# A change to a kernel

A Trainium2 kernel in raw Bass for eight cores. Each change is traced through the code before it is run; then its result is given, and at the end why.

## The inputs

From the reference program:

~~~python
D_MODEL = 1024
BATCH = 1
SEQ = 1024
DEPTH = 1
DEC_BATCH = 1
DEC_SEQ = 64
PAST_LEN = 1024
CHUNK = 64
HEAD_DIM = 64
N_HEADS = (D_MODEL // 2) // HEAD_DIM
ATT_DIM = N_HEADS * HEAD_DIM
CONV_DIM = D_MODEL // 2
CONV_W = 3
MIX_DIM = ATT_DIM + CONV_DIM
IN_DIM = 4 * ATT_DIM + N_HEADS + 4 * CONV_DIM
SPLIT_POINTS = (ATT_DIM, 2 * ATT_DIM, 3 * ATT_DIM, 4 * ATT_DIM, 4 * ATT_DIM + N_HEADS,
                4 * ATT_DIM + N_HEADS + CONV_DIM, 4 * ATT_DIM + N_HEADS + 2 * CONV_DIM,
                4 * ATT_DIM + N_HEADS + 3 * CONV_DIM)
Q_BLOCK = 128
ATTN_SCALE = HEAD_DIM ** -0.5
EPS = 1e-6
NEG = -1e30
kernel_name = "fox_shortconv_parallel_hybrid_step"
_drawn_inputs = setup_inputs
def setup_inputs(seed: int = 0) -> dict:
    key = jax.random.key(seed)
    ks = jax.random.split(key, 16)
    f32 = jnp.float32
    x_prompt = jax.random.normal(ks[0], (BATCH, SEQ, D_MODEL), f32)
    x_sample = jax.random.normal(ks[1], (DEC_BATCH, DEC_SEQ, D_MODEL), f32)
    cache_k = jax.random.normal(ks[2], (DEPTH, DEC_BATCH, PAST_LEN, N_HEADS, HEAD_DIM), f32)
    cache_v = jax.random.normal(ks[3], (DEPTH, DEC_BATCH, PAST_LEN, N_HEADS, HEAD_DIM), f32)
    cache_logf = jax.nn.log_sigmoid(3.0 + jax.random.normal(ks[4], (DEPTH, DEC_BATCH, PAST_LEN, N_HEADS), f32))
    state_conv = 0.5 * jax.random.normal(ks[5], (DEPTH, DEC_BATCH, CONV_W - 1, CONV_DIM), f32)
    norm_g = 1.0 + 0.01 * jax.random.normal(ks[6], (DEPTH, D_MODEL), f32)
    w_in = jax.random.normal(ks[7], (DEPTH, D_MODEL, IN_DIM), f32) * D_MODEL ** -0.5
    b_f = jax.random.uniform(ks[8], (DEPTH, N_HEADS), f32, minval=1.0, maxval=6.0)
    q_norm_g = 1.0 + 0.01 * jax.random.normal(ks[9], (DEPTH, HEAD_DIM), f32)
    k_norm_g = 1.0 + 0.01 * jax.random.normal(ks[10], (DEPTH, HEAD_DIM), f32)
    conv_w = jax.random.normal(ks[11], (DEPTH, CONV_W, CONV_DIM), f32) * CONV_W ** -0.5
    att_out_g = 1.0 + 0.01 * jax.random.normal(ks[12], (DEPTH, ATT_DIM), f32)
    conv_out_g = 1.0 + 0.01 * jax.random.normal(ks[13], (DEPTH, CONV_DIM), f32)
    w_out = jax.random.normal(ks[14], (DEPTH, MIX_DIM, D_MODEL), f32) * (0.5 * MIX_DIM ** -0.5)
    return {"x_prompt": x_prompt, "x_sample": x_sample, "cache_k": cache_k, "cache_v": cache_v,
            "cache_logf": cache_logf, "state_conv": state_conv, "norm_g": norm_g, "w_in": w_in,
            "b_f": b_f, "q_norm_g": q_norm_g, "k_norm_g": k_norm_g, "conv_w": conv_w,
            "att_out_g": att_out_g, "conv_out_g": conv_out_g, "w_out": w_out}
def setup_inputs(seed=0):
    import zlib
    import numpy as np
    out = dict(_drawn_inputs(seed))
    spreads = {}
    factors = {'cache_logf': 27.115,
     'state_conv': 9.285,
     'norm_g': 3.817,
     'q_norm_g': 8.0,
     'k_norm_g': 5.107,
     'att_out_g': 64.0,
     'conv_out_g': 64.0}
    for name, (base, spread) in spreads.items():
        noise = np.random.default_rng([zlib.crc32(name.encode()), seed]).standard_normal(out[name].shape)
        drawn = base * np.exp(spread * noise) if base else spread * noise
        out[name] = __import__('jax').numpy.asarray(drawn.astype(out[name].dtype))
    for name, factor in factors.items():
        out[name] = (out[name] * factor).astype(out[name].dtype)
    return out
~~~

## The kernel

This version passes the check below. Parts that the changes do not touch are left out, as marked.

~~~python
from contextlib import ExitStack
import concourse.bass as bass
from concourse import mybir
ALU = mybir.AluOpType
ACT = mybir.ActivationFunctionType
AX = mybir.AxisListType.X
F32 = mybir.dt.float32
F32R = mybir.dt.float32r
BF16 = mybir.dt.bfloat16
NCORES = 8
P = 128
DM = 1024
KD = DM // P
NH = 8
HD = 64
AD = NH * HD
CD = 512
CJ = CD // P
SEQ = 1024
NS = 64
QS = 10
PAST = 1024
PB = SEQ // P
OWN = PB - 1
NT = PB
NEW = PB
NB = 2 * PB + 1
EPS = 1e-6
HALO = 2
YC = P + QS
UC = P + HALO + QS
OC = HALO + UC
S0 = P
KVF = 2 * AD + NH
CHUNKS = [(0, 320), (320, 640), (640, KVF)]
K_A, K_B = 320, 192
V_B = 128
V_C = AD - V_B
NOWN = 24
KINDS = [("q", j) for j in range(CJ)] + [(k, j) for j in range(CJ) for k in "ChB"] + [("g", j) for j in range(CJ)] + [
    ("a", j) for j in range(CJ)]
NOUT = DM // P
OUT_ITEMS = [("z", 0), ("z", 1), ("z", 2), ("z", 3), ("a", 0), ("a", 1), ("a", 2), ("a", 3)]
SMALL = {}
for _name, _n in (("gx", KD), ("gq", 1), ("gk", 1), ("gk_row", HD), ("ga_g", CJ), ("gc_g", CJ), ("tap", CJ * 3), ("past", CJ * 2),
                  ("b_bc", NH), ("vis", NB), ("bias", NB)):
    SMALL[_name] = (sum(n for _, n in SMALL.values()), _n)
NSMALL = sum(n for _, n in SMALL.values())
TILES = list(range(PB))
XK = 2
W_FIRST = CHUNKS[0][1]
HALVES = [(slice(0, HD), slice(HD, P)), (slice(HD, P), slice(0, HD))]
WARM = 12
QUAD = 32
MASKS = P + NS + P
K_NEW_IN = 6
RAW = 3
SLOTS = RAW + 4
def build(nc, x_tiles, x_rows, x_own, w_kvf, w_blocks, small, squares, masks, cached_kt, cached_v,
          cached_lf, y_t, k_own, v_own, lf_own, k_new, v_new, lf_new, last_u):
    ctx = ExitStack()
    with ctx:
        LIMIT = 229368
        def region(first, end=LIMIT):
            spot = [first]
            def put(name, shape, dt):
                size = 2 if dt == BF16 else 4
                for n in shape[1:]:
                    size *= n
                t = nc.alloc_sbuf_tensor_at(name, shape, dt, offset=spot[0])
                spot[0] += (size + 31) // 32 * 32
                assert spot[0] <= end, (name, spot[0], end)
                return t
            return put, spot
        put, spot = region(16512)
        squares_f = put("squares_f", [P, 2 * P], F32)
        ident, upto_f = squares_f[:, 0:P], squares_f[:, P:2 * P]
        ident_b = put("ident_b", [P, P], BF16)
        future_b = put("future_b", [P, P], BF16)
# ... lines 80 to 85 left out
        small_f = put("small_f", [P, NSMALL], F32)
        gx, gq, gk, gk_row, ga_g, gc_g, tap, past, b_bc, vis, bias = (small_f[:, c0:c0 + n] for c0, n in SMALL.values())
        tap = tap.rearrange("p (j n) -> p j n", j=CJ)
        past = past.rearrange("p (j n) -> p j n", j=CJ)
# ... lines 90 to 105 left out
        neg_max = put("neg_max", [P, NH + 1], F32)
        den = put("den", [P, NH + 1], F32)
        rden = put("rden", [P, NH + 1], F32)
        ho = put("ho", [P, KD, OC], F32)
        r_own = put("r_own", [P, OC], F32)
# ... lines 111 to 115 left out
        gates, _ = region(own_at, spot[0])
# ... lines 117 to 124 left out
        conv, _ = region(conv_at, spot[0])
# ... lines 126 to 144 left out
        early, _ = region(ring_at + KD * P * 4, spot[0])
        xr1 = early("xr1", [P, KD * P], F32)
        xo = early("xo", [P, KD, OC], F32)
        first = spot[0]
        put, spot = region(first)
        x_at = first + 2 * KD * KVF * 4
        w_hi = put("w_hi", [P, KD, KVF], F32R)
        w_lo = put("w_lo", [P, KD, KVF], F32R)
        xh = put("xh", [P, 2, KD * 2 * P], F32R)
        xr0 = put("xr0", [P, KD * P], F32)
        xt = put("xt", [P, DM], F32)
        k_out = k_sq
        put, spot = region(first)
        cv = put("cv", [P, PB, AD], F32)
        sel = put("sel", [P, NH, P], F32R)
        neg_ct = put("neg_ct", [P, NB * P], F32R)
        sums_at = spot[0]
        total = put("total", [P, NB, NH], F32)
        before = put("before", [P, NB, NH], F32)
        neg_c = put("neg_c", [P, NB, NH], F32)
        neg_c2 = put("neg_c2", [P, NB, NH, 2], F32)
        p_s = put("p_s", [P, PAST + NS], F32)
        sums_end = spot[0]
        pt_s = put("pt_s", [P, PB + 1, P], F32)
        prob = put("prob", [P, 2, SEQ], F32)
        pt = put("pt", [P, 2, PB, 2, P], F32)
        assert spot[0] <= x_at + KD * 2 * P * 4
        o_s = put("o_s", [P, P], F32)
        att_t = put("att_t", [P, CJ, YC], F32)
        a_inv = put("a_inv", [P, YC], F32)
        att_g = put("att_g", [P, CJ, YC], F32)
        assert spot[0] <= x_at + KD * 2 * P * 4
        put, spot = region(x_at + KD * 2 * P * 4)
        ckt = put("ckt", [P, CJ, PAST], F32)
        y_out = put("y_out", [P, NOUT, YC], F32)
        put, _ = region(sums_at, sums_end)
        y_sum = put("y_sum", [P, 3, YC], F32)
        ps = ctx.enter_context(nc.psum_tensor("ps", [P, 8, 512], F32))
        sem = lambda name: ctx.enter_context(nc.semaphore(name))
        consts_loaded = sem("consts_loaded")
        small_loaded = sem("small_loaded")
        x_first_loaded = [sem("x_first_loaded_0"), sem("x_first_loaded_1")]
        x_loaded = [sem("x_loaded_0"), sem("x_loaded_1")]
        xt_loaded = sem("xt_loaded")
        xo_loaded = sem("xo_loaded")
        raw_loaded = [sem(f"raw_loaded_{i}") for i in range(RAW)]
        block_loaded = [sem(f"block_loaded_{i}") for i in range(SLOTS)]
        cache_k_loaded = [sem("cache_k_loaded_0"), sem("cache_k_loaded_1")]
        cache_v_loaded = sem("cache_v_loaded")
        cache_lf_loaded = sem("cache_lf_loaded")
        residual_loaded = sem("residual_loaded")
        k_stored = sem("k_stored")
        v_stored = sem("v_stored")
        lf_stored = sem("lf_stored")
        u_stored = sem("u_stored")
        y_stored = sem("y_stored")
        consts_made = sem("consts_made")
        pads_made = sem("pads_made")
        dve_chain = sem("dve_chain")
# ... lines 204 to 231 left out
        block_made = sem("block_made")
        block_taken = sem("block_taken")
        q_squared = sem("q_squared")
        q_summed = sem("q_summed")
        q_rooted = sem("q_rooted")
        q_scaled = sem("q_scaled")
        q_high_made = sem("q_high_made")
        q_ready = sem("q_ready")
        u_kept = sem("u_kept")
        z_squared = sem("z_squared")
        z_summed = sem("z_summed")
        z_rooted = sem("z_rooted")
        z_normed = sem("z_normed")
        gates_made = sem("gates_made")
        z_gated = sem("z_gated")
        f_step = sem("f_step")
        lf_made = sem("lf_made")
        sums_made = sem("sums_made")
        neg_c_made = sem("neg_c_made")
        sel_made = sem("sel_made")
        c_turned = sem("c_turned")
        c_cleared = sem("c_cleared")
        c_taken_act = sem("c_taken_act")
        c_taken_dve = sem("c_taken_dve")
        scored = sem("scored")
        max_made = sem("max_made")
        exp_made = sem("exp_made")
        p_scaled = sem("p_scaled")
        p_turned = sem("p_turned")
        p_taken_dve = sem("p_taken_dve")
        p_taken_act = sem("p_taken_act")
        sample_den_made = sem("sample_den_made")
        sample_p_taken = sem("sample_p_taken")
        sample_weighed = sem("sample_weighed")
        o_taken = sem("o_taken")
        o_turned = sem("o_turned")
        sample_put = sem("sample_put")
        weighed = sem("weighed")
        att_put = sem("att_put")
        a_squared = sem("a_squared")
        a_summed = sem("a_summed")
        a_rooted = sem("a_rooted")
        att_gated = sem("att_gated")
        out_z_made = sem("out_z_made")
        out_z_put = sem("out_z_put")
        out_a_made = sem("out_a_made")
        y_normed = sem("y_normed")
        y_last_made = sem("y_last_made")
        y_made = sem("y_made")
        LAST = NT - 1
        def chunk_bank(p, c):
            return 3 + c if p == 1 else c
        CHUNK_ORDER = [(0, 1, 2)] * LAST + [(2, 0, 1)]
        def chunks_made(p, c):
            return 3 * p + CHUNK_ORDER[p].index(c) + 1
        OWN_AT = {1: [0, 1], **{p: list(range(3 * p - 4, 3 * p - 1)) for p in range(2, LAST)}, LAST: list(range(17, NOWN))}
        def own_bank(b):
            return 6 + b if b < 2 else 3 + b % 2
        def slot(b):
            return (b + RAW) % SLOTS
        def block(b):
            i = slot(b)
            return w_raw[:, i, 0:KD * P] if i < RAW else ring[:, i - RAW, :]
        def out_block(branch, n):
            return NOWN + OUT_ITEMS.index((branch, n // 2))
        def block_ready(b):
            return block_loaded[slot(b)], 16 * ((b + RAW) // SLOTS + (slot(b) >= RAW))
        def block_used(b):
            if b < NOWN:
                return block_made, b + 1
            branch, m = OUT_ITEMS[b - NOWN]
            return (out_z_made if branch == "z" else out_a_made), 2 * m + 2
        def own_cols(kind):
            return slice(0, OC) if kind in "Ch" else slice(HALO, HALO + YC)
        def score_bank(i):
            return 3 if i % 2 else 0
        Z_BANKS = [2, 2, 2, 2, 0, 1, 2, 3]
        A_BANKS = [0, 1, 2, 3, 4, 5, 0, 1]
        def x_view(p):
            return xh[:, 1 - p % 2, :].rearrange("p (k s n) -> p k s n", s=2, n=P)
        def x_raw(p):
            return (xr1 if p == 1 else xr0)[:, :].rearrange("p (k n) -> p k n", n=P)
        C_GROUPS = [(8, 12, 0, False), (12, 16, 1, True), (16, 17, 2, False), (0, 4, 0, True), (4, 8, 1, True)]
        S_BANK = 5
        def c_taken(g):
            dve = C_GROUPS[g][3]
            return (c_taken_dve if dve else c_taken_act), sum(C_GROUPS[n][3] == dve for n in range(g + 1))
# ... lines 319 to 321 left out
            def load_x(p):
                t = TILES[p]
                if p >= 2:
                    sp.wait_ge(x_low_made, p if p > 2 else 1)
                sp.dma_start(x_raw(p), x_tiles[t]).then_inc(x_loaded[p % 2], 16)
            def load_x_part(p, k0, k1, loaded):
                sp.dma_start(x_raw(p)[:, k0:k1, :], x_tiles[TILES[p]][:, k0:k1, :]).then_inc(loaded, 16)
            def load_xt(p):
                t = TILES[p]
                if p:
                    sp.wait_ge(x_squared, p)
                sp.dma_start(xt[:, :], x_rows[t * P:(t + 1) * P, :]).then_inc(xt_loaded, 16)
            def load_w(k):
                if k >= RAW:
                    sp.wait_ge(w_low_made, k - RAW + 1)
                sp.dma_start(w_raw[:, k % RAW, :], w_kvf[:, k, :]).then_inc(raw_loaded[k % RAW], 16)
            def load_block(b):
                i = slot(b)
                if b >= SLOTS:
                    sp.wait_ge(*block_used(b - SLOTS))
                elif i < RAW:
                    sp.wait_ge(w_low_made, KD)
                elif i == RAW + 1:
                    sp.wait_ge(x_low_made, 2)
                elif i > RAW + 1:
                    sp.wait_ge(own_normed, 1)
                sp.dma_start(block(b), w_blocks[b]).then_inc(block_loaded[i], 16)
# ... lines 349 to 422 left out
        def _(act):
            def x_high(p):
                act.wait_ge(x_loaded[p % 2], 16 * (p // 2 + 1))
                if p >= 2:
                    act.wait_ge(chunk_made, 3 * (p - 1))
                k0 = XK if p < 2 else 0
                act.copy(x_view(p)[:, k0:KD, 0, :], x_raw(p)[:, k0:KD, :]).then_inc(x_high_made, 1)
            def x_first(p):
                act.wait_ge(x_first_loaded[p], 16)
                act.copy(x_view(p)[:, 0:XK, 0, :], x_raw(p)[:, 0:XK, :]).then_inc(x_first_high, 1)
            def w_high(k, c0=0, c1=KVF):
                act.wait_ge(raw_loaded[k % RAW], 16 * (k // RAW + 1))
                act.activation(w_hi[:, k, c0:c1], w_raw[:, k % RAW, c0:c1], ACT.Copy, scale=gx[:, k:k + 1]).then_inc(
                    w_high_made if c1 == KVF else w_first_high, 1)
            def tok(p):
                t = TILES[p]
                act.wait_ge(xt_loaded, 16 * (p + 1))
                act.activation(xt[:, :], xt[:, :], ACT.Square, accum_out=x_ss[:, t:t + 1]).then_inc(x_squared, 1)
                act.wait_ge(x_squared, p + 1)
                act.activation(x_rms[:, t:t + 1], x_ss[:, t:t + 1], ACT.Sqrt, scale=1.0 / DM, bias=eps_c[:, :]).then_inc(x_rooted, 1)
            def chunk_ready(p, c):
                act.wait_ge(chunk_made, chunks_made(p, c))
            def chunk_view(p, c):
                c0, c1 = CHUNKS[c]
                return ps[:, chunk_bank(p, c), 0:c1 - c0]
            def square_a(p):
                chunk_ready(p, 0)
                if p:
                    act.wait_ge(k_summed, p)
                act.activation(k_sq[:, 0:K_A], chunk_view(p, 0), ACT.Square)
            def square_b(p):
                t = TILES[p]
                bank = chunk_view(p, 1)
                chunk_ready(p, 1)
                act.activation(k_sq[:, K_A:AD], bank[:, 0:K_B], ACT.Square).then_inc(k_squared, 1)
                act.wait_ge(x_inverted, p + 1)
                if t == K_NEW_IN:
                    act.wait_ge(k_stored, 16)
                act.activation(v_sb[:, t, 0:V_B], bank[:, K_B:K_B + V_B], ACT.Copy, scale=x_inv[:, t:t + 1])
            def k_root(p):
                t = TILES[p]
                act.wait_ge(k_summed, p + 1)
                act.wait_ge(x_inverted, p + 1)
                act.activation(k_rms[:, t, :], k_ss[:, t, :], ACT.Sqrt, scale=1.0 / HD, bias=k_eps[:, t:t + 1]).then_inc(k_rooted, 1)
            def take_vf(p):
                t = TILES[p]
                bank = chunk_view(p, 2)
                chunk_ready(p, 2)
                act.wait_ge(x_inverted, p + 1)
                act.activation(v_sb[:, t, V_B:AD], bank[:, 0:V_C], ACT.Copy, scale=x_inv[:, t:t + 1])
                act.activation(fx[:, t, :], bank[:, V_C:V_C + NH], ACT.Copy, scale=x_inv[:, t:t + 1]).then_inc(vf_taken, 1)
            def kt_high(p):
                t = TILES[p]
                act.wait_ge(k_turned, p + 1)
                bank = ps[:, 5, :].rearrange("p (j n) -> p j n", j=CJ)
                if p == 0:
                    act.activation(kt_new[:, :, :], bank[:, :, 0:NS], ACT.Copy, scale=gk[:, :])
                for odd, (r, _) in enumerate(HALVES):
                    ins = act.copy(kt[r, odd:NH:2, t * P:(t + 1) * P], bank[r])
                ins.then_inc(kt_high_made, 1)
# ... lines 483 to 514 left out
            for p in range(2, LAST):
# ... lines 516 to 518 left out
                if p == 4:
                    act.wait_ge(q_summed, 2)
                    for n in range(2):
                        act.activation(q_sq[:, 2 * n:2 * n + 2, :], ps[:, 6 + n, 0:2 * YC].rearrange("p (j n) -> p j n", n=YC), ACT.Sqrt,
                                       scale=1.0 / HD, bias=eps_c[:, :]).then_inc(q_rooted, 1)
                if p == 2:
                    kt_high(0)
# ... lines 526 to 559 left out
            def take_c(g):
                s0, s1, bank, dve = C_GROUPS[g]
                if not dve:
                    act.wait_ge(c_turned, g + 1)
                    act.wait_ge(c_cleared, 1)
                    act.copy(neg_ct[0:2 * NH, s0 * P:s1 * P], ps[0:2 * NH, bank, 0:(s1 - s0) * P]).then_inc(c_taken_act, 1)
            def soft_sample():
                act.wait_ge(max_made, 1)
                act.activation(p_s[:, :], ps[:, S_BANK:S_BANK + 3, :].rearrange("p b n -> p (b n)")[:, 0:PAST + NS], ACT.Exp,
                               bias=neg_max[:, NH:NH + 1], accum_out=den[:, NH:NH + 1]).then_inc(exp_made, 1)
            def soft(i):
                act.wait_ge(max_made, i + 2)
                if i >= 2:
                    act.wait_ge(p_turned, 2 * i)
                s = score_bank(i)
                act.activation(prob[:, i % 2, :], ps[:, s:s + 2, :].rearrange("p b n -> p (b n)"), ACT.Exp,
                               bias=neg_max[:, i:i + 1], accum_out=den[:, i:i + 1]).then_inc(exp_made, 1)
            def p_second(i):
                act.wait_ge(p_turned, 2 * i + 4)
                if i >= 4:
                    act.wait_ge(weighed, i // 2 - 1)
                act.copy(pt[:, i // 2 % 2, CJ:PB, i % 2, :], ps[:, 6, :].rearrange("p (b n) -> p b n", n=P)).then_inc(p_taken_act, 1)
            def att_high(j):
                act.wait_ge(att_put, j + 1)
                act.activation(a_sq[:, j, :], att_t[:, j, :], ACT.Square).then_inc(a_squared, 1)
            for g in (0, 2):
                take_c(g)
# ... lines 587 to 596 left out
            for i in range(2, NH):
                soft(i)
                if i == 2:
                    act.wait_ge(sample_weighed, 1)
                    act.wait_ge(sample_den_made, 1)
                    act.activation(o_s[:, :], ps[:, 2, 0:P], ACT.Copy, scale=rden[:, NH:NH + 1]).then_inc(o_taken, 1)
                p_second(i - 1)
                if i == 5:
# ... lines 605 to 614 left out
        def _(pool):
# ... lines 616 to 620 left out
            pool.wait_ge(pads_made, 5)
            pool.memset(head_ones[0:HD, 0:HD], 1.0).then_inc(pads_made, 1)
            pool.memset(head_ones[HD:P, HD:P], 1.0).then_inc(pads_made, 1)
            pool.wait_ge(pads_made, 7)
            pool.wait_ge(own_squared, 1)
# ... lines 626 to 629 left out
            def fold(squares, folded, ready):
                for j in range(1, CJ):
                    pool.wait_ge(ready, j + 1)
                    if j > 1:
                        pool.wait_ge(folded, j - 1)
                    pool.tensor_tensor(squares[:, 0, :], squares[:, 0, :], squares[:, j, :], ALU.add).then_inc(folded, 1)
# ... lines 636 to 644 left out
        def _(dve):
            done = [0]
            def link(ins):
                done[0] += 1
                ins.then_inc(dve_chain, 1)
                dve.wait_ge(dve_chain, done[0])
            def x_low(p):
                dve.wait_ge(x_high_made, p + 1)
                v = x_view(p)
                ks = slice(XK if p < 2 else 0, KD)
                dve.tensor_tensor(v[:, ks, 1, :], x_raw(p)[:, ks, :], v[:, ks, 0, :].bitcast(F32), ALU.subtract).then_inc(x_low_made, 1)
            def x_first(p):
                dve.wait_ge(x_first_high, p + 1)
                v = x_view(p)
                dve.tensor_tensor(v[:, 0:XK, 1, :], x_raw(p)[:, 0:XK, :], v[:, 0:XK, 0, :].bitcast(F32), ALU.subtract).then_inc(x_first_low, 1)
            def w_lower(k, c0=0, c1=KVF):
                high, low, n = (w_high_made, w_low_made, k + 1) if c1 == KVF else (w_first_high, w_first_low, 1)
                dve.wait_ge(high, n)
                dve.scalar_tensor_tensor(out=w_lo[:, k, c0:c1], in0=w_raw[:, k % RAW, c0:c1], scalar=gx[:, k:k + 1],
                                         in1=w_hi[:, k, c0:c1].bitcast(F32), op0=ALU.mult, op1=ALU.subtract).then_inc(low, 1)
            def tok(p):
                t = TILES[p]
                dve.wait_ge(x_rooted, p + 1)
                dve.tensor_scalar(k_eps[:, t:t + 1], x_ss[:, t:t + 1], EPS / DM, EPS * EPS, ALU.mult, ALU.add)
                dve.reciprocal(x_inv[:, t:t + 1], x_rms[:, t:t + 1]).then_inc(x_inverted, 1)
            def k_sum(p):
                t = TILES[p]
                dve.wait_ge(k_squared, p + 1)
                dve.tensor_reduce(k_ss[:, t, :], k_sq[:, :].rearrange("p (h d) -> p h d", h=NH), AX, ALU.add).then_inc(k_summed, 1)
            def k_norm(p):
# ... lines 675 to 681 left out
                for c, (h0, h1) in enumerate(((0, na), (na, NH))):
                    src = ps[:, chunk_bank(p, c), 0:(h1 - h0) * HD]
                    dve.tensor_tensor(heads(kn[:, p % 2, h0 * HD:h1 * HD]), heads(src),
                                      k_inv[:, t, h0:h1].unsqueeze(2).to_broadcast([P, h1 - h0, HD]), ALU.mult).then_inc(k_taken, 1)
                if t in (0, OWN):
                    dve.wait_ge(k_taken, 2 * p + 2)
                    out = k_out if t == OWN else k_fresh
                    r = P if t == OWN else NS
                    dve.tensor_tensor(heads(out[:, :]), heads(kn[0:r, p % 2, :]),
                                      gk_row[0:r, :].unsqueeze(1).to_broadcast([r, NH, HD]), ALU.mult).then_inc(k_gained, 1)
            def kt_low(p):
                t = TILES[p]
                dve.wait_ge(kt_high_made, p + 1)
                bank = ps[:, 5, :].rearrange("p (j n) -> p j n", j=CJ)
                cols = slice(t * P, (t + 1) * P)
                for odd, (r, other) in enumerate(HALVES):
                    ins = dve.tensor_tensor(kt[other, odd:NH:2, cols], bank[r], kt[r, odd:NH:2, cols].bitcast(F32), ALU.subtract)
                ins.then_inc(kt_low_made, 1)
            def take_block(b):
# ... lines 701 to 723 left out
                if kind == "B":
                    dve.tensor_tensor(z[:, j, 0:P], got[:, 0:P], y_cv[:, 0:P], ALU.mult)
                    dve.tensor_tensor(z[:, j, S0:YC], got[:, S0:YC], y_cv[:, UC - QS:UC], ALU.mult).then_inc(block_taken, 1)
                    dve.wait_ge(block_taken, b + 1)
            def own_norm(k0, k1):
                for k in range(k0, k1):
                    ins = dve.scalar_tensor_tensor(out=ho[:, k, :], in0=xo[:, k, :], scalar=gx[:, k:k + 1], in1=r_own[:, :],
                                                   op0=ALU.mult, op1=ALU.mult)
                if k1 == KD:
                    ins.then_inc(own_normed, 1)
            def q_norm():
                dve.wait_ge(pads_made, 3)
                dve.wait_ge(q_rooted, 2)
                link(dve.reciprocal(q_sq, q_sq))
                link(dve.tensor_tensor(q_f, q_f, q_sq, ALU.mult))
                for j in range(CJ):
                    for half in range(2):
                        r = slice(half * HD, (half + 1) * HD)
                        ins = dve.tensor_scalar(qs[r, j, half * QS:(half + 1) * QS], q_f[r, j, S0:YC], gq_new[r, :], None, ALU.mult)
                ins.then_inc(q_ready, 1)
                dve.tensor_scalar(q_f[:, :, 0:P], q_f[:, :, 0:P], gq_prompt[:, :], None, ALU.mult).then_inc(q_scaled, 1)
            dve.memset(eps_c[:, :], EPS).then_inc(consts_made, 1)
            dve.wait_ge(small_loaded, 16)
# ... lines 747 to 754 left out
            w_lower(3)
            link(dve.tensor_scalar(gq_new[:, :], gq[:, :], HD ** -0.5, None, ALU.mult))
            dve.tensor_tensor(gq_prompt[:, :], gq_new[:, :], gk[:, :], ALU.mult)
            for k in range(4, 6):
                w_lower(k)
            dve.wait_ge(own_rooted, 1)
            link(dve.reciprocal(r_own[:, :], r_own[:, :]))
            own_norm(0, 3)
            w_lower(6)
# ... lines 764 to 767 left out
            dve.wait_ge(consts_loaded, 32)
            dve.tensor_copy(ident_b[:, :], ident)
            dve.tensor_copy(future_b[:, :], masks_f[:, 0:P])
            dve.tensor_copy(mask_s_b[:, :], masks_f[:, P:P + NS])
# ... lines 772 to 780 left out
            for p in range(2, LAST):
# ... lines 782 to 789 left out
                else:
                    x_low(p + 1)
                    if p == 6:
                        dve.wait_ge(q_high_made, 1)
                        dve.wait_ge(pads_made, 7)
                        for odd, (r, _) in enumerate(HALVES):
                            ins = dve.tensor_tensor(qp_lo[r, odd:NH:2, :], q_f[r, :, 0:P], qp_hi[r, odd:NH:2, :].bitcast(F32),
                                                    ALU.subtract)
# ... lines 798 to 807 left out
            dve.wait_ge(vf_taken, NT)
            link(dve.tensor_tensor(fx[:, :, :], fx[:, :, :], b_bc[:, :].unsqueeze(1).to_broadcast([P, NT, NH]), ALU.add))
            link(dve.tensor_scalar(f2[:, :, :], fx[:, :, :], -1.0, None, ALU.mult))
            dve.tensor_tensor(f1[:, :, :], fx[:, :, :], f2[:, :, :], ALU.min).then_inc(f_step, 1)
            take_block(17)
            kt_low(LAST - 1)
            dve.wait_ge(z_rooted, 1)
            link(dve.reciprocal(z_inv[:, :], z_inv[:, :]))
            dve.tensor_tensor(z[:, :, :], z[:, :, :], z_inv[:, :].unsqueeze(1).to_broadcast([P, CJ, YC]), ALU.mult).then_inc(z_normed, 1)
            take_block(18)
            dve.wait_ge(f_step, 3)
            link(dve.tensor_scalar(f4[:, :, :], f2[:, :, :], 1.0, None, ALU.add))
            link(dve.reciprocal(f1[:, :, :], f4[:, :, :]))
            link(dve.tensor_scalar(f4[:, :, :], f4[:, :, :], -1.0, None, ALU.add))
            link(dve.tensor_tensor(f4[:, :, :], f2[:, :, :], f4[:, :, :], ALU.subtract))
            link(dve.tensor_tensor(f4[:, :, :], f4[:, :, :], f1[:, :, :], ALU.mult))
            link(dve.tensor_tensor(f3[:, :, :], f3[:, :, :], f4[:, :, :], ALU.add))
            dve.wait_ge(pads_made, 3)
            dve.scalar_tensor_tensor(out=lf[:, 0:PB, :], in0=fx[:, 0:PB, :], scalar=0.0, in1=f3[:, 0:PB, :], op0=ALU.min, op1=ALU.subtract)
# ... lines 827 to 832 left out
            n = NB * NH
            link(dve.tensor_tensor(total[:, :, :], ps[:, 7, n:2 * n].rearrange("p (b h) -> p b h", h=NH),
                                   vis[:, :].unsqueeze(2).to_broadcast([P, NB, NH]), ALU.mult))
            link(dve.memset(before[:, 0:NEW + 2:NEW + 1, :], 0.0))
            for b in range(1, PB):
                link(dve.tensor_tensor(before[:, b:b + NEW + 2:NEW + 1, :], before[:, b - 1:b + NEW + 1:NEW + 1, :],
                                       total[:, b - 1:b + NEW + 1:NEW + 1, :], ALU.add))
            take_block(20)
            link(dve.tensor_tensor(before[:, NEW, :], before[:, NB - 1, :], total[:, NB - 1, :], ALU.add))
            link(dve.tensor_tensor(before[:, :, :], before[:, :, :], bias[:, :].unsqueeze(2).to_broadcast([P, NB, NH]), ALU.subtract))
            link(dve.scalar_tensor_tensor(out=neg_c[:, :, :], in0=ps[:, 7, 0:n].rearrange("p (b h) -> p b h", h=NH), scalar=-1.0,
                                          in1=before[:, :, :], op0=ALU.mult, op1=ALU.subtract))
            link(dve.tensor_copy(neg_c2[:, :, :, 0].bitcast(F32R), neg_c[:, :, :]))
            dve.tensor_tensor(neg_c2[:, :, :, 1], neg_c[:, :, :], neg_c2[:, :, :, 0], ALU.subtract).then_inc(neg_c_made, 1)
            take_block(21)
            kt_low(LAST)
            for half in range(2):
                first_of = sel_s[:, half * QS:P:QUAD].bitcast(F32)
                ins = dve.tensor_copy(sel[:, half:NH:2, :], first_of.unsqueeze(2).to_broadcast([P, CJ, P]))
            ins.then_inc(sel_made, 1)
            take_block(22)
            take_block(23)
            def take_c(g):
                s0, s1, bank, by_dve = C_GROUPS[g]
                if by_dve:
                    dve.wait_ge(c_turned, g + 1)
                    dve.wait_ge(c_cleared, 1)
                    dve.tensor_copy(neg_ct[0:2 * NH, s0 * P:s1 * P], ps[0:2 * NH, bank, 0:(s1 - s0) * P]).then_inc(c_taken_dve, 1)
            def top_sample():
                dve.wait_ge(scored, 1)
                dve.tensor_reduce(neg_max[:, NH:NH + 1], ps[:, S_BANK:S_BANK + 3, :].rearrange("p b n -> p (b n)")[:, 0:PAST + NS], AX,
                                  ALU.max, negate=True).then_inc(max_made, 1)
            def top(i):
                dve.wait_ge(scored, i + 2)
                s = score_bank(i)
                dve.tensor_reduce(neg_max[:, i:i + 1], ps[:, s:s + 2, :].rearrange("p b n -> p (b n)"), AX,
                                  ALU.max, negate=True).then_inc(max_made, 1)
            def scale_p(i):
                dve.wait_ge(exp_made, i + 2)
                link(dve.reciprocal(rden[:, i:i + 1], den[:, i:i + 1]))
                dve.tensor_scalar(prob[:, i % 2, :], prob[:, i % 2, :], rden[:, i:i + 1], None, ALU.mult).then_inc(p_scaled, 1)
            def p_first(i):
                dve.wait_ge(p_turned, 2 * i + 3)
                if i >= 4:
                    dve.wait_ge(weighed, i // 2 - 1)
                dve.tensor_copy(pt[:, i // 2 % 2, 0:CJ, i % 2, :], ps[:, 5, :].rearrange("p (b n) -> p b n", n=P)).then_inc(p_taken_dve, 1)
            def put_att(j):
                dve.wait_ge(weighed, j + 1)
                dve.tensor_copy(att_t[:, j, 0:P], ps[:, 7, j % 2 * P:(j % 2 + 1) * P]).then_inc(att_put, 1)
                dve.wait_ge(att_put, j + 1)
                dve.scalar_tensor_tensor(out=att_g[:, j, :], in0=att_t[:, j, :], scalar=ga_g[:, j:j + 1], in1=ga[:, j, :],
                                         op0=ALU.mult, op1=ALU.mult).then_inc(att_gated, 1)
            def put_z(n):
                dve.wait_ge(out_z_made, n + 1)
                dve.tensor_tensor(y_out[:, n, :], ps[:, Z_BANKS[n], 0:YC], y_out[:, n, :], ALU.add).then_inc(out_z_put, 1)
            take_c(1)
            take_c(3)
            take_c(4)
            top_sample()
            top(0)
            dve.wait_ge(exp_made, 1)
            dve.reciprocal(rden[:, NH:NH + 1], den[:, NH:NH + 1]).then_inc(sample_den_made, 1)
            dve.wait_ge(p_turned, 1)
            for half, bank in enumerate((2, 7)):
                dve.tensor_copy(pt_s[:, CJ * half:CJ * half + CJ, :], ps[:, bank, :].rearrange("p (b n) -> p b n", n=P)).then_inc(
                    sample_p_taken, 1)
            scale_p(0)
            top(1)
            p_first(0)
            for i in range(2, NH):
                scale_p(i - 1)
                top(i)
                if i == 3:
                    dve.wait_ge(o_turned, 1)
                    for half in range(2):
                        r = slice(half * HD, (half + 1) * HD)
                        src = ps[r, 2, P:2 * P].rearrange("p (j n) -> p j n", n=QUAD)
                        ins = dve.tensor_copy(att_t[r, :, S0:YC], src[:, :, half * QS:(half + 1) * QS])
                    ins.then_inc(sample_put, 1)
                    dve.wait_ge(gates_made, 2)
                    dve.wait_ge(z_normed, 1)
                    for j in range(CJ):
                        ins = dve.scalar_tensor_tensor(out=z[:, j, :], in0=z[:, j, :], scalar=gc_g[:, j:j + 1], in1=gc[:, j, :],
                                                       op0=ALU.mult, op1=ALU.mult)
                    ins.then_inc(z_gated, 1)
                if i in (4, 6):
                    put_att(i // 2 - 2)
                p_first(i - 1)
                if i == 4:
                    dve.wait_ge(residual_loaded, 16)
                if i >= 4:
                    put_z(i - 4)
            scale_p(NH - 1)
            put_att(2)
            p_first(NH - 1)
            for n in range(4, 7):
                put_z(n)
            put_z(7)
            put_att(3)
            dve.wait_ge(a_rooted, 1)
            link(dve.reciprocal(a_inv[:, :], a_inv[:, :]))
            def finish(n):
                dve.wait_ge(out_a_made, n + 1)
                if n < NOUT - 1:
                    if n >= 3:
                        dve.wait_ge(y_made, n - 2)
                    dve.tensor_tensor(y_sum[:, n % 3, :], ps[:, A_BANKS[n], 0:YC], a_inv[:, :], ALU.mult).then_inc(y_normed, 1)
                else:
                    dve.wait_ge(y_made, n - 2)
                    link(dve.tensor_tensor(y_sum[:, n % 3, :], ps[:, A_BANKS[n], 0:YC], a_inv[:, :], ALU.mult))
                    dve.tensor_tensor(y_out[:, n, :], y_out[:, n, :], y_sum[:, n % 3, :], ALU.add).then_inc(y_last_made, 1)
            for n in range(NOUT):
                finish(n)
        @program.tensor
        def _(pe):
            def product(out, a_hi, a_lo, b_hi_, b_lo_, first, last):
                pe.matmul(out, a_hi, b_hi_, start=first, stop=False)
                pe.matmul(out, a_hi, b_lo_, start=False, stop=False)
                return pe.matmul(out, a_lo, b_hi_, start=False, stop=last)
            def chunk(p, c, k):
                c0, c1 = CHUNKS[c]
                x = x_view(p)
                w = slice(c0, c1)
                return product(ps[:, chunk_bank(p, c), 0:c1 - c0], x[:, k, 0, :], x[:, k, 1, :], w_hi[:, k, w], w_lo[:, k, w],
                               k == 0, k == KD - 1)
            def chunk_whole(p, c):
                before_p = 0 if p == 2 else p - 1
                if c < 2:
                    pe.wait_ge(k_taken, 2 * before_p + c + 1)
                else:
                    pe.wait_ge(vf_taken, before_p + 1)
                for k in range(KD):
                    m = chunk(p, c, k)
                m.then_inc(chunk_made, 1)
            def turn_k(p):
                if p == 0:
                    pe.wait_ge(vf_taken, 2)
                    pe.wait_ge(consts_loaded, 32)
                else:
                    pe.wait_ge(kt_low_made, p)
                pe.wait_ge(k_taken, 2 * p + 2)
                for j in range(CJ):
                    m = pe.transpose(ps[:, 5, j * P:(j + 1) * P], kn[:, p % 2, j * P:(j + 1) * P], ident)
                m.then_inc(k_turned, 1)
            def own_block(b):
                w = block(b).rearrange("p (k n) -> p k n", k=KD)
                cols = own_cols(KINDS[b][0])
                out = ps[:, own_bank(b), 0:cols.stop - cols.start]
                pe.wait_ge(*block_ready(b))
                for k in range(KD):
                    m = pe.matmul(out, w[:, k, :], ho[:, k, cols], start=k == 0, stop=k == KD - 1)
                m.then_inc(block_made, 1)
            def own(b):
                if b == 0:
                    pe.wait_ge(own_normed, 1)
                elif b in (2, 3):
                    pe.wait_ge(k_taken, 4)
                elif b >= 4:
                    pe.wait_ge(block_taken, b - 1)
                own_block(b)
            pe.wait_ge(pads_made, 1)
            for n in range(WARM):
                pe.matmul(ps[:, 7, 0:P], ones_f[:, :], ones_f[:, :], start=True, stop=True)
            for k in range(KD):
                if k:
# ... lines 998 to 1011 left out
                if k == 3:
                    pe.wait_ge(own_folded, 3)
                    pe.matmul(ps[:, 6, 0:OC], ones_f[:, :], own_sq[:, 0, :], start=True, stop=True).then_inc(own_summed, 1)
            own(0)
            own(1)
            for p in range(2, LAST):
# ... lines 1018 to 1021 left out
                if p == 4:
                    pe.wait_ge(q_squared, 1)
                    pe.wait_ge(pads_made, 7)
                    for n in range(2):
                        pe.matmul(ps[:, 6 + n, 0:2 * YC], head_ones[:, :], q_sq[:, 2 * n:2 * n + 2, :].rearrange("p j n -> p (j n)"),
                                  start=True, stop=True).then_inc(q_summed, 1)
                turn_k(0 if p == 2 else p - 1)
                chunk_whole(p, 1)
# ... lines 1030 to 1038 left out
            pe.wait_ge(z_folded, CJ - 1)
            pe.matmul(ps[:, 7, 0:YC], ones_f[:, :], z_sq[:, 0, :], start=True, stop=True).then_inc(z_summed, 1)
            chunk_whole(LAST, 0)
            own(18)
# ... lines 1043 to 1046 left out
            n = NB * NH
            pe.matmul(ps[:, 7, 0:n], upto_f, lf[:, :, :], start=True, stop=True).then_inc(sums_made, 1)
            pe.matmul(ps[:, 7, n:2 * n], ones_f[:, :], lf[:, :, :], start=True, stop=True).then_inc(sums_made, 1)
            own(19)
            own(20)
# ... lines 1052 to 1055 left out
            def turn_c(g):
                s0, s1, bank, _ = C_GROUPS[g]
                for s in range(s0, s1):
                    m = pe.transpose(ps[0:2 * NH, bank, (s - s0) * P:(s - s0 + 1) * P],
                                     neg_c2[:, s, :, :].rearrange("p h n -> p (h n)"), ident)
                m.then_inc(c_turned, 1)
            pe.wait_ge(neg_c_made, 1)
# ... lines 1063 to 1068 left out
            for half in (1, 0):
                pe.wait_ge(cache_k_loaded[half], 16)
                for j in range(CJ):
                    pe.matmul(ps[j * QUAD:(j + 1) * QUAD, S_BANK + half, :], qs[:, j, :], ckt[:, j, half * 512:(half + 1) * 512],
                              start=True, stop=True)
            for g in (3, 4):
                pe.wait_ge(*c_taken(g - 3))
                turn_c(g)
            def score_sample():
                for g in (0, 1, 2):
                    pe.wait_ge(*c_taken(g))
                for half in range(2):
                    c0 = (NEW + 1) * P + half * 512
                    pe.matmul(ps[:, S_BANK + half, :], sel_s[:, :], neg_ct[:, c0:c0 + 512], start=False, stop=True, skip_group_check=True)
                out = ps[:, S_BANK + 2, 0:NS]
                for j in range(CJ):
                    pe.matmul(ps[j * QUAD:(j + 1) * QUAD, S_BANK + 2, 0:NS], qs[:, j, :], kt_new[:, j, :], start=True, stop=True)
                pe.matmul(out, sel_s[:, :], neg_ct[:, NEW * P:NEW * P + NS], start=False, stop=False, skip_group_check=True)
                pe.matmul(out, ident_b[:, :], mask_s_b[:, :], start=False, stop=True, skip_group_check=True).then_inc(scored, 1)
            def score(i):
                if i == 0:
                    pe.wait_ge(sel_made, 1)
                    pe.wait_ge(q_ready, 2)
                    pe.wait_ge(kt_low_made, PB)
                    pe.wait_ge(*c_taken(3))
                    pe.wait_ge(*c_taken(4))
                elif i == 1:
                    pe.wait_ge(block_taken, NOWN)
                else:
                    pe.wait_ge(exp_made, i)
                for half in range(2):
                    out = ps[:, score_bank(i) + half, :]
                    cols = slice(half * 512, (half + 1) * 512)
                    pe.matmul(out, qp_hi[:, i, :], kt[:, i, cols], start=True, stop=False)
                    pe.matmul(out, qp_lo[:, i, :], kt[:, i, cols], start=False, stop=False)
                    m = pe.matmul(out, sel[:, i, :], neg_ct[:, cols], start=False, stop=half == 0)
                m = pe.matmul(out[:, 512 - P:512], ident_b[:, :], future_b[:, :], start=False, stop=True)
                m.then_inc(scored, 1)
            def turn_p(i):
                pe.wait_ge(p_scaled, i + 1)
                for g in range(2):
                    if g:
                        pe.wait_ge(p_taken_act, i + 1)
                    elif i:
                        pe.wait_ge(p_taken_dve, i)
                    for n in range(CJ):
                        b = CJ * g + n
                        m = pe.transpose(ps[:, 5 + g, n * P:(n + 1) * P], prob[:, i % 2, b * P:(b + 1) * P], ident)
                    m.then_inc(p_turned, 1)
            def turn_sample():
                pe.wait_ge(exp_made, 1)
                for b in range(PB):
                    m = pe.transpose(ps[:, 2 if b < CJ else 7, b % CJ * P:(b % CJ + 1) * P], p_s[:, b * P:(b + 1) * P], ident)
                m.then_inc(p_turned, 1)
                pe.transpose(ps[0:NS, 6, 0:P], p_s[:, PAST:PAST + NS], ident).then_inc(p_turned, 1)
            def weigh_sample(part):
                pe.wait_ge(sample_p_taken, part + 1)
                if part == 0:
                    pe.wait_ge(cache_v_loaded, 16)
                for b in range(CJ * part, CJ * part + CJ):
                    for j in range(CJ):
                        rows_j = slice(j * QUAD, (j + 1) * QUAD)
                        pe.matmul(ps[rows_j, 2, 0:P], pt_s[:, b, rows_j], cv[:, b, j * P:(j + 1) * P], start=b == 0, stop=False)
                if part:
                    pe.wait_ge(p_taken_act, 1)
                    for j in range(CJ):
                        rows_j = slice(j * QUAD, (j + 1) * QUAD)
                        m = pe.matmul(ps[rows_j, 2, 0:P], pt_s[0:NS, NEW, rows_j], v_sb[0:NS, 0, j * P:(j + 1) * P], start=False, stop=True)
                    m.then_inc(sample_weighed, 1)
            def weigh(p, part):
                if part == 0:
                    pe.wait_ge(p_taken_dve, 2 * p + 2)
                    if p >= 2:
                        pe.wait_ge(att_put, p - 1)
                else:
                    pe.wait_ge(p_taken_act, 2 * p + 3)
                cols = slice(p % 2 * P, (p % 2 + 1) * P)
                for b in range(CJ * part, CJ * part + CJ):
                    for n, (r, _) in enumerate(HALVES):
                        m = pe.matmul(ps[r, 7, cols], v_sb[:, b, p * P + n * HD:p * P + (n + 1) * HD], pt[:, p % 2, b, n, :],
                                      start=b == 0, stop=b == PB - 1)
                if part:
                    m.then_inc(weighed, 1)
            def project(branch, n, bank, k0, k1):
                b = out_block(branch, n)
                src = z if branch == "z" else att_g
                w = block(b).rearrange("p (i k n) -> p i k n", i=2, k=CJ)
                if k0 == 0:
                    pe.wait_ge(*block_ready(b))
                for k in range(k0, k1):
                    if branch == "a":
                        pe.wait_ge(att_gated, k + 1)
                    m = pe.matmul(ps[:, bank, 0:YC], w[:, n % 2, k, :], src[:, k, :], start=k == 0, stop=k == CJ - 1)
                if k1 == CJ:
                    m.then_inc(out_z_made if branch == "z" else out_a_made, 1)
            def out_z(n):
                bank = Z_BANKS[n]
                if n == 0:
                    pe.wait_ge(z_gated, 1)
                    pe.wait_ge(sample_put, 1)
                if bank == 2:
                    last = max([m for m in range(n) if Z_BANKS[m] == bank], default=-1)
                    if last >= 0:
                        pe.wait_ge(out_z_put, last + 1)
                else:
                    pe.wait_ge(exp_made, NH + 1 if bank == 3 else NH)
                project("z", n, bank, 0, CJ)
            def out_a_bank(n):
                bank = A_BANKS[n]
                if bank in A_BANKS[0:n]:
                    pe.wait_ge(y_normed, A_BANKS.index(bank) + 1)
                elif bank in Z_BANKS:
                    pe.wait_ge(out_z_put, max(m for m in range(NOUT) if Z_BANKS[m] == bank) + 1)
                elif bank == 5:
                    pe.wait_ge(p_taken_dve, NH)
                else:
                    pe.wait_ge(exp_made, NH + 1)
            score_sample()
            score(0)
# ... lines 1188 to 1191 left out
            for i in range(2, NH):
# ... lines 1193 to 1195 left out
                elif i == 3:
                    pe.wait_ge(o_taken, 1)
                    pe.transpose(ps[:, 2, P:2 * P], o_s[:, :], ident).then_inc(o_turned, 1)
                if i >= 3:
                    weigh((i - 3) // 2, (i - 3) % 2)
# ... lines 1201 to 1211 left out
            EARLY = 3
# ... lines 1213 to 1216 left out
            pe.wait_ge(p_taken_act, NH + 1)
            pe.matmul(ps[:, 6, 0:YC], ones_f[:, :], a_sq[:, 0, :], start=True, stop=True).then_inc(a_summed, 1)
            for n in range(EARLY):
                project("a", n, A_BANKS[n], CJ - 1, CJ)
# ... lines 1221 to 1224 left out
_OUTS = [("y_t", (P, NOUT, YC)), ("k_own", (P, AD)), ("v_own", (P, AD)), ("lf_own", (P, NH)), ("k_new", (NS, AD)),
         ("v_new", (NS, AD)), ("lf_new", (NS, NH)), ("last_u", (P, CJ, 4))]
def kernel(**inputs):
# ... lines 1228 to 1234 left out
    def by_row_block(m):
        return np.ascontiguousarray(m.reshape(KD, P, -1).transpose(1, 0, 2))
    def by_channel(m):
        return np.ascontiguousarray(m.reshape(-1, CJ, P).transpose(2, 1, 0))
# ... lines 1239 to 1245 left out
    shared = {
# ... lines 1247 to 1250 left out
        "cached_lf": a["cache_logf"][0, 0].reshape(PB, P, NH).transpose(1, 0, 2),
        "squares": np.concatenate([np.eye(P, dtype=np.float32), (q[:, None] <= q[None, :]).astype(np.float32)], axis=1),
    }
    gains = {
        "gx": a["norm_g"][0].reshape(KD, P).T, "gq": np.tile(a["q_norm_g"][0], 2)[:, None], "gk": np.tile(a["k_norm_g"][0], 2)[:, None],
        "gk_row": np.broadcast_to(a["k_norm_g"], (P, HD)), "ga_g": by_channel(a["att_out_g"])[:, :, 0],
        "gc_g": by_channel(a["conv_out_g"])[:, :, 0], "tap": by_channel(a["conv_w"][0]), "b_bc": np.broadcast_to(a["b_f"], (P, NH)),
    }
    masks = np.zeros((P, MASKS), np.float32)
    masks[:, 0:P] = np.where(q[None, :] > q[:, None], hidden, z32)
    row = np.arange(P)
    row_used = row % QUAD < 2 * QS
# ... lines 1263 to 1288 left out
        after = np.arange(NS)[None, :] > q0 + row[:, None] % QUAD % QS
# ... lines 1290 to 1295 left out
    args = {n[3:]: nc.dram_tensor(n, v.shape, F32, kind="ExternalInput").ap() for n, v in maps[0].items()}
    for n, shape in _OUTS:
        args[n] = nc.dram_tensor(f"out_{n}", shape, F32, kind="ExternalOutput").ap()
# ... lines 1299 to 1310 left out
~~~

## The check

Each version is built for the chip and then run in the instruction-level simulator with its race detector on. The run must end, and the outputs must be finite and agree with the reference within bounds. A version can fail by a data race, a semaphore race, a deadlock, NaN or inf, wrong values, a read of memory that it has not written, or a refusal by the build. The simulator fills memory that was never written with NaN and refuses most reads of bytes that still belong to an earlier tile. The race detector takes semaphore waits and drains, with what follows from them, as order. Queue order serves between TensorE's matmuls and transposes, except in the row-tile case below; on another engine it does not order a compute instruction's write after an earlier compute instruction's read, whatever the distance. It also counts as data races, when nothing orders them, two engines on one PSUM bank and 32-partition quadrant, reads included; two matmuls from different row tiles of one tiling mode into one bank and quadrant; and two Pool instructions in which different Q7 cores both read or both write the same 16 partitions, the cores being counted from each operand's start partition. A wait on an engine's compute instruction covers its earlier compute instructions. Most reads of SBUF or PSUM bytes last written under another tensor's name are refused, padding included.

## Change 1, to the kernel above

~~~diff
--- before.py
+++ after.py
@@ -170,6 +170,7 @@
         pt = put("pt", [P, 2, PB, 2, P], F32)
         assert spot[0] <= x_at + KD * 2 * P * 4
         o_s = put("o_s", [P, P], F32)
+        rden_b = put("rden_b", [P, P], F32)
         att_t = put("att_t", [P, CJ, YC], F32)
         a_inv = put("a_inv", [P, YC], F32)
         att_g = put("att_g", [P, CJ, YC], F32)
@@ -256,7 +257,7 @@
         scored = sem("scored")
         max_made = sem("max_made")
         exp_made = sem("exp_made")
-        p_scaled = sem("p_scaled")
+        den_inverted = sem("den_inverted")
         p_turned = sem("p_turned")
         p_taken_dve = sem("p_taken_dve")
         p_taken_act = sem("p_taken_act")
@@ -267,6 +268,7 @@
         o_turned = sem("o_turned")
         sample_put = sem("sample_put")
         weighed = sem("weighed")
+        rden_spread = sem("rden_spread")
         att_put = sem("att_put")
         a_squared = sem("a_squared")
         a_summed = sem("a_summed")
@@ -867,18 +869,20 @@
                 s = score_bank(i)
                 dve.tensor_reduce(neg_max[:, i:i + 1], ps[:, s:s + 2, :].rearrange("p b n -> p (b n)"), AX,
                                   ALU.max, negate=True).then_inc(max_made, 1)
-            def scale_p(i):
+            def invert_den(i):
                 dve.wait_ge(exp_made, i + 2)
-                link(dve.reciprocal(rden[:, i:i + 1], den[:, i:i + 1]))
-                dve.tensor_scalar(prob[:, i % 2, :], prob[:, i % 2, :], rden[:, i:i + 1], None, ALU.mult).then_inc(p_scaled, 1)
+                dve.reciprocal(rden[:, i:i + 1], den[:, i:i + 1]).then_inc(den_inverted, 1)
             def p_first(i):
                 dve.wait_ge(p_turned, 2 * i + 3)
                 if i >= 4:
                     dve.wait_ge(weighed, i // 2 - 1)
                 dve.tensor_copy(pt[:, i // 2 % 2, 0:CJ, i % 2, :], ps[:, 5, :].rearrange("p (b n) -> p b n", n=P)).then_inc(p_taken_dve, 1)
             def put_att(j):
+                c0 = j % 2 * P
+                dve.wait_ge(rden_spread, j + 1)
+                link(dve.tensor_copy(rden_b[:, :], ps[:, 7, 2 * P + c0:3 * P + c0]))
                 dve.wait_ge(weighed, j + 1)
-                dve.tensor_copy(att_t[:, j, 0:P], ps[:, 7, j % 2 * P:(j % 2 + 1) * P]).then_inc(att_put, 1)
+                dve.tensor_tensor(att_t[:, j, 0:P], ps[:, 7, c0:c0 + P], rden_b[:, :], ALU.mult).then_inc(att_put, 1)
                 dve.wait_ge(att_put, j + 1)
                 dve.scalar_tensor_tensor(out=att_g[:, j, :], in0=att_t[:, j, :], scalar=ga_g[:, j:j + 1], in1=ga[:, j, :],
                                          op0=ALU.mult, op1=ALU.mult).then_inc(att_gated, 1)
@@ -896,12 +900,12 @@
             for half, bank in enumerate((2, 7)):
                 dve.tensor_copy(pt_s[:, CJ * half:CJ * half + CJ, :], ps[:, bank, :].rearrange("p (b n) -> p b n", n=P)).then_inc(
                     sample_p_taken, 1)
-            scale_p(0)
             top(1)
+            invert_den(0)
             p_first(0)
             for i in range(2, NH):
-                scale_p(i - 1)
                 top(i)
+                invert_den(i - 1)
                 if i == 3:
                     dve.wait_ge(o_turned, 1)
                     for half in range(2):
@@ -922,7 +926,7 @@
                     dve.wait_ge(residual_loaded, 16)
                 if i >= 4:
                     put_z(i - 4)
-            scale_p(NH - 1)
+            invert_den(NH - 1)
             put_att(2)
             p_first(NH - 1)
             for n in range(4, 7):
@@ -1105,7 +1109,7 @@
                 m = pe.matmul(out[:, 512 - P:512], ident_b[:, :], future_b[:, :], start=False, stop=True)
                 m.then_inc(scored, 1)
             def turn_p(i):
-                pe.wait_ge(p_scaled, i + 1)
+                pe.wait_ge(exp_made, i + 2)
                 for g in range(2):
                     if g:
                         pe.wait_ge(p_taken_act, i + 1)
@@ -1140,6 +1144,12 @@
                     pe.wait_ge(p_taken_dve, 2 * p + 2)
                     if p >= 2:
                         pe.wait_ge(att_put, p - 1)
+                    pe.wait_ge(den_inverted, 2 * p + 2)
+                    for n, (r, _) in enumerate(HALVES):
+                        i = 2 * p + n
+                        m = pe.matmul(ps[r, 7, (2 + p % 2) * P:(3 + p % 2) * P], rden[:, i:i + 1].to_broadcast([P, HD]), ident,
+                                      start=True, stop=True)
+                    m.then_inc(rden_spread, 1)
                 else:
                     pe.wait_ge(p_taken_act, 2 * p + 3)
                 cols = slice(p % 2 * P, (p % 2 + 1) * P)
~~~

### Trace

1. The hunks in order.
 - `rden_b` `[P, P]` F32 goes in after `o_s`, moving `att_t`, `a_inv` and `att_g` by 512 bytes.
 - Semaphore `p_scaled` becomes `den_inverted`, and `rden_spread` is added.
 - `scale_p` becomes `invert_den`: the reciprocal alone, with `prob` left unscaled.
 - `put_att` waits on `rden_spread`, copies bank 7 columns 256:384 (or 384:512) to `rden_b`, then waits on `weighed` and multiplies.
 - The DVE calls are reordered: `top` now precedes `invert_den`.
 - `turn_p` waits on `exp_made >= i + 2`.
 - `weigh(p, 0)` waits on `den_inverted >= 2p + 2` and issues two matmuls into bank 7, columns `(2 + p % 2) * P`, then increments `rden_spread`.

2. Space, relative to `first`.
 - The bound is 66048 + 8192 = 74240 bytes.
 - `cv` 16384, `sel` 4096 and `neg_ct` 8704 give 29184. The three 544-byte sums, `neg_c2` 1088 and `p_s` 4352 bring 36256.
 - `pt_s` 4608, `prob` 8192, `pt` 16384 and `o_s` 512 bring 65952, and `rden_b` 66464.
 - `att_t` 2208, `a_inv` 576 (padded) and `att_g` 2208 end at 71456. Both asserts hold with 2784 bytes left.

3. Is the algebra right? The stationary operand is `rden[:, i:i + 1].to_broadcast([P, HD])`, and the moving one is `ident`. The Trainium skill gives `lhsT.T @ rhs`, so out[m, n] is rden[n] in all 64 rows. The weighed output likewise has queries along its columns, and half n belongs to head 2p + n. Scaling after the weighted sum equals scaling before it. Unscaled probabilities are at most about 1 because `neg_max` is the bias, so `den` is at least about 1. The values hold.

4. Operands of the new matmuls: both are F32 in SBUF, K = 128, M = 64, N = 128, starting at output partitions 0 and 64. The output is 128 columns inside one bank. In `put_att` the multiply takes one tensor from PSUM and `rden_b` from SBUF, which is legal for DVE. `rden_b` is fully written under its own name by the linked copy before the multiply reads it.

5. Does `start=True` clear an open group? Bits are cleared over bank 7 in the written quadrants. `weigh(p, 0)` follows `weigh(p - 1, 1)` in PE order, so the former group has ended. The following weigh matmuls at b == 0 have their own `start=True`, which leaves the spread data alone. This closes.

6. Removed order: `turn_p` formerly depended on DVE through `p_scaled`.
 - `prob` is now written only by `soft(i)`, which increments `exp_made`. The sample takes the first increment, so head i gives i + 2, and the wait matches.
 - Reuse of `prob` still has `act.wait_ge(p_turned, 2 * i)`.
 - `put_att(0)` must finish with bank 7 before `weigh(1, 0)`, which has no `att_put` wait. It waits on `p_taken_dve >= 4`, which is `p_first(3)` at DVE trip 4, issued after `put_att(0)`. That wait covers it.
 - `weigh(2, 0)` and `weigh(3, 0)` have `att_put >= 1` and 2, plus `p_taken_dve` 6 and 8, given after `put_att(1)` and `put_att(2)`.

7. Deadlock? `weigh(0, 0)` at PE trip 3 needs `den_inverted` 2, from `invert_den(1)` at DVE trip 2. `weigh(1, 0)` needs 4, from trip 4; `weigh(2, 0)` needs 6, from trip 6. `weigh(3, 0)` needs 8, from `invert_den(NH - 1)`, ahead of `put_att(2)`. No cycle shows. One writer increments each new semaphore, so its counts are monotone.

8. The new read in `put_att`: what keeps PE off bank 7 during the copy? `dve.wait_ge(rden_spread, j + 1)` is met when the second spread matmul of `weigh(j, 0)` completes. PE then goes straight on with the weigh matmuls into `ps[r, 7, cols]`: 8 in part 0 and 8 in part 1. The copy reads bank 7 over all 128 partitions. The columns differ, but bank and quadrants are the same. The Trainium skill's PSUM page says a different address in the same bank and quadrant still collides. The wait that covers the weigh matmuls, `dve.wait_ge(weighed, j + 1)`, stands after the copy.

9. Could an earlier DVE wait cover those matmuls anyway? Take j = 0 at DVE trip 4. Before it come `top(4)` (`scored >= 6`) and `invert_den(3)` (`exp_made >= 5`). `weigh(0, 0)` is in PE trip 3. If `score(4)` opens PE trip 4, part 0 is covered, but `weigh(0, 1)` comes later in that trip. The position of `score` in the loop is left out, so j = 2 serves as a second test.

10. j = 2: `weigh(2, 0)` is in PE trip 7, `(7 - 3) // 2`, and `weigh(2, 1)` falls after the loop. DVE reaches `put_att(2)` after `scored >= 9`, `exp_made >= 9` and `put_z(3)`. The first two come from score 7, which is not after `weigh(2, 1)`. The exact place of `out_z(3)` is left out, but a z block running ahead of trip 7's end would not cover part 1 either.

11. Could PE instead wait for the copy? `weigh(p, 1)` has only `p_taken_act >= 2 * p + 3`: for p = 0 that is `p_second(1)`, for p = 2 `p_second(5)`. The first does not follow `put_att(0)`, nor the second `put_att(2)`. `turn_p(7)`'s `p_taken_dve >= 7` is given by `p_first(6)` in DVE trip 7, before `put_att(2)`. So neither side waits for the other: a PE write and a DVE read stand unordered in one bank and quadrant.

12. Remaining: `rden_b` is rewritten by the next `put_att` only after `dve.wait_ge(att_put, j + 1)` covered its reader. `rden` columns are written once each, and `den_inverted` orders the PE read.

13. Forecast: values, space and progress hold. The copy out of bank 7, guarded only by `rden_spread`, meets the part 1 weigh matmuls in the same bank without order, first at j = 0 and again at j = 2. Hidden lines of the PE loop could move the details but are unlikely to cover every j. A PSUM bank conflict reported as a data race is expected.

Verdict before the run: it fails with a data race (chance of passing: 5 in 100).

### Result

The version failed with a data race.

~~~text
PsumBankConflict: PSUM bank conflict (core 0): DVE READ(ps) and the earlier PE WRITE(ps) both use PSUM bank 7, partitions 0-31, and nothing orders them: the earlier instruction is PE instruction #973 and engine DVE is only synchronized with PE instructions through #966.
Prior Instruction I-2277 :  PE Matmult out=[dt.float32@ps_set+3584:[[4096, 64], [1, 128]]] in=[dt.float32@pt_119_set+1792:[[4096, 128], [1, 128]], dt.float32@v_sb_96_set+3584:[[4096, 128], [1, 64]]] start_tensor_calc=False stop_tensor_calc=True tile_size=(128, 64) tile_position=(0, 0) 
Current Instruction I-1058 : DVE TensorCopy wait:S[rden_spread]>=1 out=[dt.float32@rden_b_121_set:[[128, 128], [1, 128]]] in=[dt.float32@ps_set+3840:[[4096, 128], [1, 128]]]  update:S[dve_chain]++1
~~~

## Trying a fix

Step 8 found it: I-1058 is the `rden_b` copy of `put_att(0)`, behind only `rden_spread >= 1`. I-2277, PE #973, is `weigh(0, 1)` at b = 7, n = 0. The `weighed` wait must precede the copy, which mends every j.

~~~diff
--- before.py
+++ after.py
@@ -881,6 +881,6 @@
                 c0 = j % 2 * P
                 dve.wait_ge(rden_spread, j + 1)
+                dve.wait_ge(weighed, j + 1)
                 link(dve.tensor_copy(rden_b[:, :], ps[:, 7, 2 * P + c0:3 * P + c0]))
-                dve.wait_ge(weighed, j + 1)
                 dve.tensor_tensor(att_t[:, j, 0:P], ps[:, 7, c0:c0 + P], rden_b[:, :], ALU.mult).then_inc(att_put, 1)
                 dve.wait_ge(att_put, j + 1)
~~~

`weighed >= j + 1` covers both parts of `weigh(j, ...)` before either DVE read of bank 7. The next spread stands behind `p_taken_dve` 4, 6 or 8, given after `put_att(0)`, `put_att(1)` or `put_att(2)`. The unpatched kernel also waited for `weighed` there, so no cycle is added; space and counts are unchanged. The remaining risk is a second fault in left-out PE lines or in the new broadcast operand's values. A pass is likely. Chance of passing: 90 in 100.

The patched version passed the check.

The run confirms that the patched version passes with every `put_att` read of bank 7 behind `weighed`; it was not run on a chip. The patch cures the fault. It gives up the overlap of the `rden_b` copy with the weigh matmuls, and leaves `dve.wait_ge(rden_spread, j + 1)` redundant, since `weighed` comes later in PE order. The change's unscaled `prob` and later scaling remain.

## Why change 1 failed

The rule that decides the case is the check's: two engines on one PSUM bank and 32-partition quadrant need an order, reads included, whatever the columns. Before the change, the only `put_att` read of bank 7 followed the `weighed` wait.

On a chip. The hazard is real there too: the Trainium skill's PSUM page says that the hardware does not arbitrate, raises `PSUM_COLLISION`, and that colliding reads mostly return wrong data. Not run on a chip.

The trace in hindsight. The forecast was right. Step 8 decided it, and steps 9 and 11 placed the pair: at j = 0 the copy meets `weigh(0, 1)`. Part 0 is not at fault there: the message has DVE synchronized through #966, and `weigh(0, 0)` comes before that. The byte total of step 2 recounts to 71456 against 74240, and the semaphore counts of steps 6, 7 and 11 hold.

Steps 9 and 10 leaned on left-out lines of the PE loop, for the places of `score` and `out_z`. The message settles the doubt for j = 0. The message names only the pair at j = 0, so the race that step 10 expects at j = 2 is an inference that the run does not show; in the patched version the `weighed` wait stands before the copy for that j as well.

To carry over. When a change adds a read of new columns in a PSUM bank that TensorE is still filling, check every matmul into that bank and quadrant, and not only the one that wrote those columns: either the reader waits for it, or it waits for the read.
